# A change to a kernel

A Trainium2 kernel in Tile for eight cores. Each change is traced through the code before it is run; then its result is given, and at the end why.

## The inputs

From the reference program:

~~~python
D_MODEL = 1024
BATCH = 1
SEQ = 512
DEPTH = 1
D_MIX = D_MODEL
N_HEADS_A = 8
HEAD_DIM_A = 64
D_A = N_HEADS_A * HEAD_DIM_A
N_IDX_HEADS = 8
IDX_DIM = 32
TOPK_MAX = 256
Q_BLOCK = 128
N_HEADS_M = 4
HEAD_DIM_M = 128
D_M = N_HEADS_M * HEAD_DIM_M
CONV_K = 4
CHUNK = 64
N_GROUPS = 4
EXPERTS_PER_GROUP = 8
N_EXPERTS = N_GROUPS * EXPERTS_PER_GROUP
TOP_K_EXPERTS = 2
D_EXPERT = 256
D_PLE = 256
LN_EPS = 1e-5
NEG_BIG = -1e30
DEEPNORM_ALPHA = (2.0 * DEPTH) ** 0.25
DEEPNORM_BETA = (8.0 * DEPTH) ** -0.25
IN_SPLITS = (D_A, D_A, D_A, N_IDX_HEADS * IDX_DIM, IDX_DIM, N_IDX_HEADS, D_M, D_M, D_M, D_M, N_HEADS_M, N_HEADS_M)
D_IN_PROJ = 3 * D_A + N_IDX_HEADS * IDX_DIM + IDX_DIM + N_IDX_HEADS + 4 * D_M + 2 * N_HEADS_M
kernel_name = 'hymba_dsa_mlstm_hiermoe_deepnorm'
~~~

The reference program's inputs, by name, type and shape, before any split over the cores:

~~~text
x: bfloat16 [1, 512, 1024]
p: bfloat16 [1, 1, 512, 256]
w_in: bfloat16 [1, 1024, 3888]
b_igate: bfloat16 [1, 4]
b_fgate: bfloat16 [1, 4]
conv_w: bfloat16 [1, 4, 1024]
conv_b: bfloat16 [1, 1024]
gn_w: bfloat16 [1, 512]
w_out: bfloat16 [1, 1024, 1024]
ln1_g: bfloat16 [1, 1024]
ln1_b: bfloat16 [1, 1024]
router_group_w: bfloat16 [1, 1024, 4]
router_group_b: bfloat16 [1, 4]
router_expert_w: bfloat16 [1, 1024, 32]
router_expert_b: bfloat16 [1, 32]
expert_w_gate: bfloat16 [1, 32, 1024, 256]
expert_w_up: bfloat16 [1, 32, 1024, 256]
expert_w_down: bfloat16 [1, 32, 256, 1024]
ln2_g: bfloat16 [1, 1024]
ln2_b: bfloat16 [1, 1024]
ple_gate_w: bfloat16 [1, 1024, 1024]
ple_proj_w: bfloat16 [1, 256, 1024]
~~~

## The kernel

This version passes the check below. Parts that the changes do not touch are left out, as marked.

~~~python
import numpy as np
from concourse import mybir, bass
AF = mybir.ActivationFunctionType
OP = mybir.AluOpType
AX = mybir.AxisListType
F32 = mybir.dt.float32
I32 = mybir.dt.int32
BF = mybir.dt.bfloat16
G8 = [list(range(8))]
CORES = ("core_a", "core_b", "hbm")
BIG = float(2.0 ** 100)
ALPHA = float(2.0 ** 0.25)
EPS = 1e-5
GONE = -3.0e38
CAP = 128
def input_shard_spec():
    return {
        "p": (None, None, CORES, None),
        "gn_w": (None, CORES),
        "b_igate": (None, ("core_a", "core_b")),
        "b_fgate": (None, ("core_a", "core_b")),
        "expert_w_gate": (None, CORES, None, None),
        "expert_w_up": (None, CORES, None, None),
        "expert_w_down": (None, CORES, None, None),
    }
def _tables():
    import ml_dtypes
    bf = ml_dtypes.bfloat16
    i128 = np.arange(128)
    i512 = np.arange(512)
    caus = np.zeros((8, 128, 256), np.float32)
    for c in range(8):
        for h in range(2):
            rows = c * 64 + np.arange(64)
            keys = h * 256 + np.arange(256)
            caus[c, h * 64:(h + 1) * 64] = np.where(keys[None, :] <= rows[:, None], 0.0, -BIG)
    up = (i128[:, None] <= i128[None, :]).astype(np.float32)
    ii = np.zeros((128, 128), np.float32)
    for h in range(2):
        for g in range(2):
            ii[g * 64 + np.arange(64), h * 64 + np.arange(64)] = 1.0
    low = np.zeros((128, 128), np.float32)
    low[np.arange(64), 64 + np.arange(64)] = 1.0
    dmask = np.where(up > 0, 0.0, -BIG)
# ... lines 45 to 57 stand in the diff
    PE, V, S, P, SY = nc.tensor, nc.vector, nc.scalar, nc.gpsimd, nc.sync
    out = outs[0]
    T = {k: nc.inline_tensor(np.ascontiguousarray(v), name="tab_" + k) for k, v in _tables().items()}
    pid = SY.partition_id()
    hd = pid // 2
# ... lines 63 to 70 stand in the diff
        def ps(name="ps", dt=F32):
            return PS.tile([128, 512 if dt == F32 else 1024], dt, name=name, tag="ps")
        def ct(shape, dt, name):
            return C.tile(shape, dt, name=name, tag=tags.get(name, name))
        def big(name):
            return W.tile([128, 512], F32, name=name, tag="big", bufs=4)
        def gate(dst, src):
            P.tensor_copy(dst, src)
        def ld(dst, src, eng=None):
            (eng or SY).dma_start(out=dst, in_=src)
        eyeb = ct([128, 128], BF, "eyeb")
        ld(eyeb[:], T["eyeb"][:, :], S)
        wki = ct([128, 8, 40], BF, "wki")
        ld(wki[:], w_d[:, :, 1792:1832], S)
        xo = ct([64, 1024], BF, "xo")
# ... lines 86 to 96 stand in the diff
        V.memset(negs[:], -1.0)
        epsc = ct([128, 1], F32, "epsc")
        V.memset(epsc[:], EPS)
# ... lines 100 to 106 stand in the diff
                PE.transpose(tp[:, k * 64:(k + 1) * 64], xo[:, k * 128:(k + 1) * 128], eyeb[0:64, 0:64])
            xoT = ct([128, 8, 64], BF, "xoT")
            V.tensor_copy(xoT[:], tp[:, 0:512].rearrange("p (k t) -> p k t", k=8))
            kp = ps()
            for k in range(8):
                PE.matmul(kp[0:32, 0:64], wki[:, k, 0:32], xoT[:, k, :], start=(k == 0), stop=(k == 7))
            kso = ct([96, 64], BF, "kso")
# ... lines 114 to 124 stand in the diff
            gate(wtm[0:1, 0, 130:195:64], kso[0:1, 0:2])
            ld(wtm[:, :, 0:64], w_d[:, :, bass.ds(3368 + pid * 64, 64)])
            ld(wtm[:, :, 64:65], w_d[:, :, bass.ds(3880 + hd, 1)])
            ld(wtm[:, :, 65:66], w_d[:, :, bass.ds(3884 + hd, 1)])
# ... lines 129 to 178 stand in the diff
            for j in range(4):
                lp = ps()
                for i in range(2):
                    h = 2 * j + i
                    for f in range(2):
                        PE.matmul(lp[f * 64:(f + 1) * 64, i * 256:(i + 1) * 256], qs[:, h * 64:(h + 1) * 64],
                                  ksv[:, f * 256:(f + 1) * 256], start=True, stop=True)
                rl = big("rl")
# ... lines 187 to 227 stand in the diff
            thr = ct([128, 1], F32, "thr")
            V.reduce_max(thr[0:64, :], srev[:], axis=AX.X)
            V.tensor_copy(thr[64:128, :], thr[0:64, :])
# ... lines 231 to 242 stand in the diff
            V.scalar_tensor_tensor(w0[:], w0[:], rr[:], eqm[:], OP.is_le, OP.mult)
# ... lines 244 to 373 stand in the diff
                    PE.matmul(sp[:, f * 256:(f + 1) * 256], tb[:, 1024 + f * 128:1152 + f * 128], mk[:],
# ... lines 375 to 385 stand in the diff
            def att_b(j):
                pt = ps()
                for s in range(4):
# ... lines 389 to 397 stand in the diff
                    for s in range(4):
                        PE.matmul(op[i * 64:(i + 1) * 64, 0:64], vg[:, 2 * j + i, s, :],
                                  pTs[j][:, s * 128 + i * 64:s * 128 + (i + 1) * 64], start=(s == 0), stop=(s == 3))
                ya = yas[j] = W.tile([128, 2, 64], BF, name="ya", bufs=4)
                S.copy(ya[:, 0, :], op[:, 0:64])
                V.tensor_sub(ya[:, 1, :], op[:, 0:64], ya[:, 0, :])
            def att_d(j):
                for l in range(2):
                    for n in range(2):
                        PE.matmul(mx[n * 64:(n + 1) * 64, :], yas[j][:, l, :], wouta[:, j, n * 512:(n + 1) * 512],
                                  start=False, stop=(j == 3 and l == 1))
            def mix_m(rs):
                for R in rs:
# ... lines 411 to 455 stand in the diff
            ld(rwb[:, :, 4:36], ins["router_expert_w"][0].rearrange("(k p) n -> p k n", p=128))
            rbb = ct([64, 36], BF, "rbb")
            ld(rbb[:, 0:4], ins["router_group_b"][:, :].to_broadcast([64, 4]))
            ld(rbb[:, 4:36], ins["router_expert_b"][:, :].to_broadcast([64, 32]))
            gbc = ct([128, 2, 8], BF, "gbc")
            ld(gbc[:, 0, :], ins["ln1_g"][0].rearrange("(k p) -> p k", p=128))
            ld(gbc[:, 1, :], ins["ln1_b"][0].rearrange("(k p) -> p k", p=128))
            gate(wgu[0:1, :, 0, 256:257], ymr[0:1, 0:4, 0:1])
            for e in range(4):
                ld(wgu[:, e, :, 256:512], ins["expert_w_up"][0, e].rearrange("(k p) f -> p k f", p=128))
            wed = ct([128, 4, 2, 1024], BF, "wed")
            gate(wed[0:1, :, 0, 0:1], ymr[0:1, 0:4, 0:1])
            for e in range(4):
# ... lines 469 to 500 stand in the diff
        def ln_stats(stats_src, mv):
            ls = W.tile([128, 2, 6], F32, name="ls")
            for i, s_ in enumerate(stats_src):
                V.bn_stats(ls[:, i, :], s_)
            V.bn_aggr(mv[:, 0:2], ls[:, 0:len(stats_src), :])
            V.scalar_tensor_tensor(mv[:, 1:2], mv[:, 0:1], mv[:, 0:1], mv[:, 1:2], OP.mult, OP.add)
            pp = ps()
            PE.matmul(pp[:, 0:2], pair, mv[:, 0:2], start=True, stop=True)
            V.tensor_copy(mv[:, 2:4], pp[:, 0:2])
            V.scalar_tensor_tensor(mv[:, 4:5], mv[:, 2:3], mv[:, 2:3], mv[:, 3:4], OP.mult, OP.subtract)
            S.activation(mv[:, 5:6], mv[:, 4:5], AF.Ln, bias=epsc[:], scale=-1.0)
            S.activation(mv[:, 5:6], mv[:, 5:6], AF.Exp, scale=-0.5)
        u1 = ct([128, 512], F32, "u1")
        V.scalar_tensor_tensor(u1[:], xh[:], ALPHA, mx[:], OP.mult, OP.add)
        mv1 = ct([128, 8], F32, "mv1")
        ln_stats([u1[:]], mv1)
        u1p = ps()
        for j in range(4):
            PE.transpose(u1p[:, j * 128:(j + 1) * 128], u1[:, j * 128:(j + 1) * 128], eye)
        u1T = ct([128, 4, 2, 64], F32, "u1T")
        S.copy(u1T[:], u1p[:].rearrange("p (j n t) -> p j n t", j=4, n=2))
        rl_ = ps()
        for n in range(2):
            for j in range(4):
                PE.matmul(rl_[0:64, 0:36], u1T[:, j, n, :], rwg[:, 0, n * 4 + j, :], start=(n == 0 and j == 0),
                          stop=(n == 1 and j == 3))
        x1 = ct([128, 512], F32, "x1")
        x1b = ct([128, 512], BF, "x1b")
        V.scalar_tensor_tensor(u1[:], u1[:], mv1[:, 2:3], lnb[:, 0, :], OP.subtract, OP.mult)
        V.scalar_tensor_tensor(x1b[:], u1[:], mv1[:, 5:6], lnb[:, 1, :], OP.mult, OP.add)
        xg = ct([128, 8, 512], BF, "xg")
        with tc.collective(replica_groups=G8, shared_outs=[xg[:]], sems=1) as cc:
            inc = cc.remote_dma_broadcast_einops(xg[:], x1b[:].rearrange_multi_partition("(j q) f -> j q f", q=16),
                                                 remote_sem=cc.sems[0], repeat="R j q f -> S (R q) j f")
            cc.wait_inc(cc.sems[0], inc, acquire=[xg[:]])
# ... lines 536 to 572 left out
        with tc.collective(replica_groups=G8, shared_outs=[cmb[:]], sems=1) as cc:
            inc = cc.remote_dma_broadcast_einops(cmb[:], cb[:].rearrange_multi_partition("(j q) e -> j q e", q=16),
                                                 remote_sem=cc.sems[0], rearrange="R j q (S e) -> S (R q) j e")
            cc.wait_inc(cc.sems[0], inc, acquire=[cmb[:]])
# ... lines 577 to 579 left out
        wpg = ct([128, 8, 1024], BF, "wpg")
# ... lines 581 to 587 left out
        PE.matmul(rkp[:, 0:16], upo[:, 0:128], ind[:].rearrange("p b e -> p (b e)"), start=True, stop=False,
                  skip_group_check=True)
# ... lines 590 to 599 left out
        def expert_pass(p, ysd):
            rkb = ct([128, 4, 4], BF, "rkb")
            V.tensor_scalar(rkb[:], rk[:], float(p * CAP), None, OP.subtract)
            Gm = ct([128, 4, 4, CAP], BF, "Gm")
            Gc = ct([128, 4, 4, CAP], BF, "Gc")
# ... lines 605 to 609 left out
            xgT = ct([128, 8, 4 * CAP], BF, "xgT")
            for k in range(8):
                gp = ps("gat")
                n, kk = k // 4, k % 4
# ... lines 614 to 620 left out
            Sm = ct([128, 4, 4, 128], BF, "Sm")
            def smt(e):
                tp_ = ps("tp", BF)
# ... lines 624 to 641 left out
            ye = ct([128, 4, 1024], BF, "ye")
# ... lines 643 to 656 left out
            for n in range(2):
                for b in range(4):
# ... lines 659 to 661 left out
                    dst = ysd[:, n * 4 + b, :]
# ... lines 663 to 668 left out
        ysd = ct([128, 8, 512], BF, "ysd")
# ... lines 670 to 677 left out
        yr = ct([128, 8, 512], BF, "yr")
        with tc.collective(replica_groups=G8, shared_outs=[yr[:]], sems=1) as cc:
            inc = cc.remote_dma_broadcast_einops(yr[:].rearrange_multi_partition("(j q) r f -> j q r f", q=16), ysd[:],
                                                 remote_sem=cc.sems[0], rearrange="R (S q) j f -> S j q R f")
            cc.wait_inc(cc.sems[0], inc, acquire=[yr[:]])
# ... lines 683 to 692 left out
        for R in range(8):
            PE.matmul(ysum[:], eyeb[:], yr[:, R, :], start=(R == 0), stop=(R == 7))
        u2 = ct([128, 512], F32, "u2")
# ... lines 696 to 698 left out
        x2 = ct([128, 512], F32, "x2")
# ... lines 700 to 719 left out
        fin = ct([128, 8, 512], BF, "fin")
        with tc.collective(replica_groups=G8, shared_outs=[fin[:]], sems=1) as cc:
            inc = cc.remote_dma_broadcast_einops(fin[:], fo[:], remote_sem=cc.sems[0], repeat="R p f -> S p R f")
            cc.wait_inc(cc.sems[0], inc, acquire=[fin[:]])
# ... lines 724 to 726 left out
~~~

## The check

Each version is built for the chip and then run in the instruction-level simulator with its race detector on. The run must end, and the outputs must be finite and agree with the reference within bounds. A version can fail by a data race, a semaphore race, a deadlock, NaN or inf, wrong values, a read of memory that it has not written, or a refusal by the build. The simulator fills memory that was never written with NaN and refuses most reads of bytes that still belong to an earlier tile. Tile gives a tile its slot at its first write; tiles of one tag take their slots in the order in which the code first writes them, while other ready work may be reordered; a deadlock over slots is found when the kernel is built.

## Change 1, to the kernel above

~~~diff
--- before.py
+++ after.py
@@ -45,13 +45,13 @@
     iota = np.broadcast_to(1.0 + i128[None, :], (128, 128))
     half = (i128[:, None] < 64)
     tb = np.concatenate([up, np.ones((128, 384)), ii, low, dmask, iota, ii * half, ii * (1 - half)], axis=1)
-    slopes = 8.0 * 2.0 ** (-np.arange(1, 9))
+    slopes = 2.0 ** (-np.arange(1, 9))
     al = np.zeros((2, 1024), np.float32)
     al[:, 0:512] = np.repeat(slopes, 64)[None, :]
     al[0, 512:] = (i512 // 8) * 8
     al[1, 512:] = i512 % 8
     return dict(caus=caus.astype(bf), tb=tb.astype(bf), al=al.astype(bf),
-                tf=np.concatenate([np.eye(128), 0.5 * ii], axis=1).astype(np.float32),
+                tf=np.concatenate([np.eye(128), 0.5 * ii, up], axis=1).astype(np.float32),
                 eyeb=np.eye(128).astype(bf))
 def kernel(tc, ins, outs):
     nc = tc.nc
@@ -63,8 +63,8 @@
     oth = pid + 1 - (pid % 2) * 2
     x_d = ins["x"][0]
     w_d = ins["w_in"][0].rearrange("(k p) n -> p k n", p=128)
-    tags = {"xg": "xt", "xgT": "xT", "ysd": "kg", "fin": "vg", "wpg": "woutm", "ye": "wT", "Gm": "wtm", "Gc": "wm",
-            "Sm": "tok", "u2": "qk", "yr": "widx", "wouta": "widx", "x1": "qpl", "x2": "xo", "u1T": "wqk"}
+    tags = {"xg": "vg", "xgT": "xT", "ysd": "kg", "fin": "vg", "wpg": "woutm", "ye": "wT", "Gm": "wtm", "Gc": "wm",
+            "Sm": "tok", "u2": "qk", "yr": "widx", "wouta": "widx", "x1": "kf", "x2": "xo", "u1T": "wqk"}
     with tc.sbuf_pool(name="c", bufs=1) as C, tc.sbuf_pool(name="w", bufs=2) as W, \
             tc.psum_pool(name="ps", bufs=8) as PS, \
             nc.allow_non_contiguous_dma(reason="small per-head columns"):
@@ -86,11 +86,11 @@
         ld(xo[:], x_d[bass.ds(pid * 64, 64), :])
         widx = ct([128, 8, 256], BF, "widx")
         ld(widx[:], w_d[:, :, 1536:1792])
-        xt = ct([128, 4, 1024], BF, "xt")
-        for b in range(4):
-            ld(xt[:, b, :], x_d[b * 128:(b + 1) * 128, :])
         caus = ct([128, 256], BF, "caus")
         ld(caus[:], T["caus"][bass.ds(pid, 1), :, :].rearrange("o p s -> (o p) s"))
+        wqk = ct([128, 8, 128], BF, "wqk")
+        ld(wqk[:, :, 0:64], w_d[:, :, bass.ds(512 + pid * 64, 64)])
+        ld(wqk[:, :, 64:128], w_d[:, :, bass.ds(pid * 64, 64)])
         ones = ct([1, 128], F32, "ones")
         V.memset(ones[:], 1.0)
         negs = ct([1, 128], F32, "negs")
@@ -100,7 +100,16 @@
         hm = ct([128, 1], F32, "hm")
         V.memset(hm[0:64, :], 0.0)
         V.memset(hm[64:128, :], -1.0)
-        with tc.manual_schedule(engines={mybir.EngineType.PE, mybir.EngineType.Activation}):
+        srt = ct([128, 136], F32, "srt")
+        V.memset(srt[:, 0:1], BIG)
+        tok = ct([128, 4, 260], F32, "tok")
+        P.memset(tok[:, :, 258:259], 1.0)
+        zrow = ct([1, 512], F32, "zrow")
+        P.memset(zrow[:], 0.0)
+        onef = ct([128, 128], F32, "onef")
+        P.memset(onef[:], 1.0)
+        ET = mybir.EngineType
+        with tc.manual_schedule(engines={ET.PE, ET.Activation, ET.DVE, ET.Pool}):
             S.preload_act_table_set("natural_log_exp_and_others")
             tp = ps("tp", BF)
             for k in range(8):
@@ -114,11 +123,22 @@
             S.copy(kso[0:32, :], kp[0:32, 0:64])
             V.tensor_copy(kso[64:96, :], kp[0:32, 0:64])
             V.tensor_sub(kso[32:64, :], kp[0:32, 0:64], kso[0:32, :])
-            wqk = ct([128, 8, 128], BF, "wqk")
-            gate(wqk[0:1, 0, 0:1], kso[0:1, 0:1])
-            gate(wqk[0:1, 0, 64:65], kso[0:1, 0:1])
-            ld(wqk[:, :, 0:64], w_d[:, :, bass.ds(512 + pid * 64, 64)])
-            ld(wqk[:, :, 64:128], w_d[:, :, bass.ds(pid * 64, 64)])
+            ks = ct([96, 8, 64], BF, "ks")
+            xT = ct([128, 8, 512], BF, "xT")
+            with tc.collective(replica_groups=G8, shared_outs=[xT[:], ks[:]], sems=2) as cc:
+                i0 = cc.remote_dma_broadcast_einops(xT[:].rearrange("p k (r t) -> p k r t", r=8), xoT[:], remote_sem=cc.sems[0],
+                                                    repeat="R p k t -> S p k R t")
+                i1 = cc.remote_dma_broadcast_einops(ks[:], kso[:], remote_sem=cc.sems[1], repeat="R p t -> S p R t")
+                cc.wait_inc(cc.sems[0], i0, acquire=[xT[:]])
+                cc.wait_inc(cc.sems[1], i1, acquire=[ks[:]])
+            wm = ct([128, 8, 256], BF, "wm")
+            gate(wm[0:1, 0, 0:129:128], kso[0:1, 0:2])
+            ld(wm[:, :, 0:128], w_d[:, :, bass.ds(1832 + hd * 128, 128)])
+            ld(wm[:, :, 128:256], w_d[:, :, bass.ds(2344 + hd * 128, 128)])
+            cwb = ct([128, 2, 5], BF, "cwb")
+            for i in range(2):
+                ld(cwb[:, i, 0:4], ins["conv_w"][0][:, bass.ds(i * 512 + hd * 128, 128)].rearrange("j p -> p j"))
+                ld(cwb[:, i, 4:5], ins["conv_b"][:, bass.ds(i * 512 + hd * 128, 128)].rearrange("o p -> p o"))
             wtm = ct([128, 8, 258], BF, "wtm")
             gate(wtm[0:1, 0, 0:66:65], kso[0:1, 0:2])
             gate(wtm[0:1, 0, 64:67:2], kso[0:1, 0:2])
@@ -129,50 +149,40 @@
             ld(wtm[:, :, 66:130], w_d[:, :, bass.ds(1024 + pid * 64, 64)])
             ld(wtm[:, :, 130:194], w_d[:, :, bass.ds(2856 + pid * 64, 64)])
             ld(wtm[:, :, 194:258], w_d[:, :, bass.ds(2856 + oth * 64, 64)])
-            wm = ct([128, 8, 256], BF, "wm")
-            gate(wm[0:1, 0, 0:129:128], kso[0:1, 0:2])
-            ld(wm[:, :, 0:128], w_d[:, :, bass.ds(1832 + hd * 128, 128)])
-            ld(wm[:, :, 128:256], w_d[:, :, bass.ds(2344 + hd * 128, 128)])
+            bif = ct([128, 2], BF, "bif")
+            ld(bif[:, 0:1], ins["b_igate"][:, :].to_broadcast([128, 1]))
+            ld(bif[:, 1:2], ins["b_fgate"][:, :].to_broadcast([128, 1]))
+            tf = ct([128, 384], F32, "tf")
+            ld(tf[:], T["tf"][:, :])
+            eye, pair, upf = tf[:, 0:128], tf[:, 128:256], tf[:, 256:384]
             tb = ct([128, 1280], BF, "tb")
             gate(tb[0:1, 0:1], kso[0:1, 0:1])
             ld(tb[:], T["tb"][:, :])
             upo, onesb, ii, low = tb[:, 0:512], tb[:, 128:256], tb[:, 512:640], tb[:, 640:768]
             dmask, iota = tb[:, 768:896], tb[:, 896:1024]
-            tf = ct([128, 256], F32, "tf")
-            ld(tf[:], T["tf"][:, :])
-            eye, pair = tf[:, 0:128], tf[:, 128:256]
             al = ct([2, 1024], BF, "al")
             ld(al[:], T["al"][:, :])
-            cwb = ct([128, 2, 5], BF, "cwb")
-            for i in range(2):
-                ld(cwb[:, i, 0:4], ins["conv_w"][0][:, bass.ds(i * 512 + hd * 128, 128)].rearrange("j p -> p j"))
-                ld(cwb[:, i, 4:5], ins["conv_b"][:, bass.ds(i * 512 + hd * 128, 128)].rearrange("o p -> p o"))
-            bif = ct([128, 2], BF, "bif")
-            ld(bif[:, 0:1], ins["b_igate"][:, :].to_broadcast([128, 1]))
-            ld(bif[:, 1:2], ins["b_fgate"][:, :].to_broadcast([128, 1]))
             gnb = ct([128, 64], BF, "gnb")
             ld(gnb[:], ins["gn_w"][:, :].to_broadcast([128, 64]))
-            ks = ct([96, 8, 64], BF, "ks")
-            with tc.collective(replica_groups=G8, shared_outs=[ks[:]], sems=1) as cc:
-                inc = cc.remote_dma_broadcast_einops(ks[:], kso[:], remote_sem=cc.sems[0], repeat="R p t -> S p R t")
-                cc.wait_inc(cc.sems[0], inc, acquire=[ks[:]])
-            wp = ps()
-            for i in range(2):
-                for k in range(8):
-                    PE.matmul(wp[i * 64:(i + 1) * 64, 0:8], xoT[:, k, :], wki[:, k, 32:40], start=(k == 0), stop=(k == 7))
+            qs = ct([96, 512], BF, "qs")
             wsel = ct([128, 8], F32, "wsel")
-            V.tensor_copy(wsel[:], wp[:, 0:8])
             qp = ps()
-            for h in range(8):
-                for k in range(8):
-                    PE.matmul(qp[0:32, h * 64:(h + 1) * 64], widx[:, k, h * 32:(h + 1) * 32], xoT[:, k, :],
-                              start=(k == 0), stop=(k == 7))
-            qs = ct([96, 512], BF, "qs")
-            S.copy(qs[0:32, :], qp[0:32, :])
-            V.tensor_sub(qs[64:96, :], qp[0:32, :], qs[0:32, :])
-            V.tensor_copy(qs[32:64, :], qs[0:32, :])
-            cb2 = ct([128, 256], BF, "cb2")
-            P.tensor_scalar(cb2[:], caus[:], -BIG, None, OP.add)
+            for g in range(2):
+                for h in range(4 * g, 4 * g + 4):
+                    for k in range(8):
+                        PE.matmul(qp[0:32, h * 64:(h + 1) * 64], widx[:, k, h * 32:(h + 1) * 32], xoT[:, k, :],
+                                  start=(k == 0), stop=(k == 7))
+                if g == 0:
+                    wp = ps()
+                    for i in range(2):
+                        for k in range(8):
+                            PE.matmul(wp[i * 64:(i + 1) * 64, 0:8], xoT[:, k, :], wki[:, k, 32:40], start=(k == 0), stop=(k == 7))
+                q_ = slice(g * 256, (g + 1) * 256)
+                S.copy(qs[0:32, q_], qp[0:32, q_])
+                V.tensor_sub(qs[64:96, q_], qp[0:32, q_], qs[0:32, q_])
+                V.tensor_copy(qs[32:64, q_], qs[0:32, q_])
+                if g == 0:
+                    V.tensor_copy(wsel[:], wp[:, 0:8])
             sc0 = ct([128, 256], F32, "sc0")
             sc1 = ct([128, 256], F32, "sc1")
             ksv = ks[:].rearrange("p r t -> p (r t)")
@@ -187,41 +197,205 @@
                 S.activation(rl[:], lp[:], AF.Relu)
                 for i in range(2):
                     h = 2 * j + i
-                    V.scalar_tensor_tensor(sc0[:], rl[:, i * 256:(i + 1) * 256], wsel[:, h:h + 1],
-                                           caus[:] if h == 0 else sc0[:], OP.mult, OP.add)
-            xT = ct([128, 8, 512], BF, "xT")
-            for kk in range(4):
-                tp = ps("tp", BF)
-                for k in range(2):
-                    for b in range(4):
-                        PE.transpose(tp[:, k * 512 + b * 128:k * 512 + (b + 1) * 128],
-                                     xt[:, b, (2 * kk + k) * 128:(2 * kk + k + 1) * 128], eyeb[:])
-                dst = xT[:, 2 * kk:2 * kk + 2, :]
-                src = tp[:].rearrange("p (k t) -> p k t", k=2)
-                if kk % 2:
-                    S.copy(dst, src)
-                else:
-                    V.tensor_copy(dst, src)
+                    if h == 1:
+                        V.tensor_scalar(sc1[:], rl[:, 256:512], wsel[:, 1:2], None, OP.mult)
+                    else:
+                        acc = sc1 if i else sc0
+                        V.scalar_tensor_tensor(acc[:], rl[:, i * 256:(i + 1) * 256], wsel[:, h:h + 1],
+                                               caus[:] if h == 0 else acc[:], OP.mult, OP.add)
+            V.tensor_add(sc0[:], sc0[:], sc1[:])
+            cb2 = ct([128, 256], BF, "cb2")
+            P.tensor_scalar(cb2[:], caus[:], -BIG, None, OP.add)
+            w0 = ct([128, 256], F32, "w0")
+            state = [0, sc0]
+            def topk(n):
+                for r in range(state[0], state[0] + n):
+                    cur = state[1]
+                    V.max(srt[:, 1 + 8 * r:9 + 8 * r], cur[:])
+                    if r < 15:
+                        nxt = sc1 if r % 2 == 0 else w0
+                        V.match_replace(nxt[:], srt[:, 1 + 8 * r:9 + 8 * r], cur[:], GONE)
+                        state[1] = nxt
+                state[0] += n
+            def xk(k):
+                return xT[:, k, :]
             ap_ = ps()
             for k in range(8):
-                PE.matmul(ap_[:], wqk[:, k, :], xT[:, k, :], start=(k == 0), stop=(k == 7))
-            khl = ct([128, 512], BF, "khl")
-            qpl = ct([128, 2, 512], BF, "qpl")
-            S.copy(khl[0:64, :], ap_[0:64, :])
-            S.copy(qpl[64:128, 0, :], ap_[64:128, :])
-            V.tensor_sub(khl[64:128, :], ap_[0:64, :], khl[0:64, :])
-            V.tensor_sub(qpl[64:128, 1, :], ap_[64:128, :], qpl[64:128, 0, :])
-            P.tensor_copy(qpl[0:64], qpl[64:128])
-            srt = ct([128, 136], F32, "srt")
-            V.memset(srt[:, 0:1], BIG)
-            w0 = ct([128, 256], F32, "w0")
-            cur = sc0
-            for r in range(16):
-                V.max(srt[:, 1 + 8 * r:9 + 8 * r], cur[:])
-                if r < 15:
-                    nxt = sc1 if r % 2 == 0 else w0
-                    V.match_replace(nxt[:], srt[:, 1 + 8 * r:9 + 8 * r], cur[:], GONE)
-                    cur = nxt
+                PE.matmul(ap_[:], wqk[:, k, :], xk(k), start=(k == 0), stop=(k == 7))
+            kf = ct([64, 512], F32, "kf")
+            qf = ct([64, 512], F32, "qf")
+            S.copy(kf[:], ap_[0:64, :])
+            S.mul(qf[:], ap_[64:128, :], 0.125)
+            kg = ct([64, 8, 512], F32, "kg")
+            qr = ct([64, 8, 64], F32, "qr")
+            cw = ct([128, 2, 5], F32, "cw")
+            P.tensor_copy(cw[:], cwb[:])
+            with tc.collective(replica_groups=G8, shared_outs=[kg[:], qr[:]], sems=2) as cc:
+                i0 = cc.remote_dma_broadcast_einops(kg[:], kf[:], remote_sem=cc.sems[0], repeat="R p s -> S p R s")
+                i1 = cc.remote_dma_broadcast_einops(qr[:], qf[:], remote_sem=cc.sems[1], rearrange="R p (S t) -> S p R t")
+                cc.wait_inc(cc.sems[0], i0, acquire=[kg[:]])
+                cc.wait_inc(cc.sems[1], i1, acquire=[qr[:]])
+            qk = ct([128, 2, 512], F32, "qk")
+            bf2 = ct([128, 3], F32, "bf2")
+            zps = []
+            for i in range(2):
+                zp = ps()
+                zps.append(zp)
+                for k in range(8):
+                    PE.matmul(zp[:], wm[:, k, i * 128:(i + 1) * 128], xk(k), start=(k == 0), stop=(k == 7))
+            tpps = []
+            for b in range(4):
+                tpp = ps()
+                tpps.append(tpp)
+                for k in range(8):
+                    PE.matmul(tpp[:, 0:258], xT[:, k, b * 128:(b + 1) * 128], wtm[:, k, :], start=(k == 0), stop=(k == 7))
+            cvs = []
+            def conv(i):
+                zp = zps[i]
+                cv = big("cv")
+                cvs.append(cv)
+                S.activation(cv[:], zp[:], AF.Identity, bias=cw[:, i, 4:5], scale=cw[:, i, 3:4])
+                for j in range(1, 4):
+                    tap = W.tile([128, 512], F32, name="tap", tag="pr", bufs=3)
+                    S.activation(tap[:, 0:512 - j], zp[:, 0:512 - j], AF.Identity, scale=cw[:, i, 3 - j:4 - j])
+                    P.tensor_add(cv[:, j:], cv[:, j:], tap[:, 0:512 - j])
+            conv(0)
+            topk(8)
+            P.tensor_copy(bf2[:, 0:2], bif[:])
+            P.tensor_scalar(bf2[:, 2:3], bif[:, 1:2], -1.0, None, OP.mult)
+            for b in range(4):
+                S.copy(tok[:, b, 0:258], tpps[b][:, 0:258])
+            ig = ct([128, 4], F32, "ig")
+            fa = ct([128, 4], F32, "fa")
+            gl = ct([128, 2, 4], F32, "gl")
+            P.tensor_scalar(ig[:], tok[:, :, 64], bf2[:, 0:1], None, OP.add)
+            S.activation(fa[:], tok[:, :, 65], AF.Abs, bias=bf2[:, 1:2])
+            S.activation(fa[:], fa[:], AF.Exp, scale=-1.0)
+            S.activation(gl[:, 1, :], tok[:, :, 65], AF.Relu, bias=bf2[:, 2:3], scale=-1.0)
+            S.activation(gl[:, 0, :], fa[:], AF.Ln, bias=1.0)
+            vg = ct([128, 8, 4, 64], F32, "vg")
+            with tc.collective(replica_groups=G8, shared_outs=[vg[:]], sems=1) as cc:
+                i2 = cc.remote_dma_broadcast_einops(vg[:], tok[:, :, 66:130], remote_sem=cc.sems[0], repeat="R p b c -> S p R b c")
+                cc.wait_inc(cc.sems[0], i2, acquire=[vg[:]])
+            conv(1)
+            acp = ps()
+            for l in (1, 0):
+                PE.matmul(acp[:, 0:4], upf, gl[:, l, :], start=(l == 1), stop=False, skip_group_check=True)
+                for b in range(3):
+                    PE.matmul(acp[:, b + 1:4], onef[:], gl[:, l, b:b + 1].to_broadcast([128, 3 - b]), start=False,
+                              stop=False, skip_group_check=True)
+            PE.matmul(acp[:, 0:4], eye, ig[:], start=False, stop=True, skip_group_check=True)
+            cols = ct([128, 8], F32, "cols")
+            S.copy(cols[:, 0:4], acp[:, 0:4])
+            arow_p = ps()
+            for b in range(4):
+                PE.matmul(arow_p[0:1, b * 128:(b + 1) * 128], cols[:, b:b + 1], eye, start=True, stop=True)
+            mrow = ct([1, 512], F32, "mrow")
+            V.tensor_tensor_scan(mrow[:], arow_p[0:1, :], zrow[:], 0.0, OP.max, OP.max)
+            topk(8)
+            sps = []
+            def att_qk(j):
+                sp = ps("att")
+                sps.append(sp)
+                for i in range(2):
+                    PE.matmul(sp[i * 64:(i + 1) * 64, :], qr[:, 2 * j + i, :], kg[:, 2 * j + i, :], start=True,
+                              stop=False, skip_group_check=True)
+                PE.matmul(sp[:], al[:, j * 128:(j + 1) * 128], al[:, 512:1024], start=False, stop=False, skip_group_check=True)
+            att_qk(0)
+            colp = ps()
+            for b in range(4):
+                PE.matmul(colp[:, b:b + 1], mrow[:, b * 128:(b + 1) * 128], ones[:, 0:1], start=True, stop=True)
+            mb, md = ps("mb"), ps("md")
+            PE.matmul(md[:], negs[:, :], mrow[:], start=True, stop=False, skip_group_check=True)
+            PE.matmul(md[:].rearrange("p (b t) -> p b t", b=4), eyeb[:], dmask.unsqueeze(1).to_broadcast([128, 4, 128]),
+                      start=False, stop=True, skip_group_check=True)
+            PE.matmul(mb[:], negs[:, :], mrow[:], start=True, stop=True)
+            for i in range(2):
+                S.activation(qk[:, i, :], cvs[i][:], AF.Silu)
+            so = ct([128, 4, 64], F32, "so")
+            S.activation(so[:], tok[:, :, 0:64], AF.Tanh, scale=0.5)
+            S.preload_act_table_set("natural_log_exp_and_others")
+            S.copy(cols[:, 4:8], colp[:, 0:4])
+            fl = ct([128, 4], F32, "fl")
+            P.tensor_sub(fl[:], cols[:, 0:4], ig[:])
+            P.tensor_sub(fl[:], fl[:], cols[:, 4:8])
+            S.activation(fl[:], fl[:], AF.Exp)
+            wT = ct([128, 4, 512], F32, "wT")
+            for b in range(4):
+                n = 512 - b * 128
+                D = big("D")
+                S.activation(D[:, 0:128], md[:, b * 128:(b + 1) * 128], AF.Exp, bias=cols[:, b:b + 1])
+                if b < 3:
+                    S.activation(D[:, 128:n], mb[:, (b + 1) * 128:512], AF.Exp, bias=cols[:, b:b + 1])
+                sp = ps()
+                PE.matmul(sp[:, 0:n], qk[:, 1, b * 128:(b + 1) * 128], qk[:, 0, b * 128:], start=True, stop=True)
+                S.copy(wT[:, b, b * 128:], sp[:, 0:n])
+                P.tensor_mul(wT[:, b, b * 128:], wT[:, b, b * 128:], D[:, 0:n])
+            gnh = ct([128, 64], F32, "gnh")
+            P.tensor_scalar(gnh[:], gnb[:], 0.5, None, OP.mult)
+            P.tensor_scalar(fl[:], fl[:], float(128.0 ** 0.5), None, OP.mult)
+            wouta = ct([128, 4, 1024], BF, "wouta")
+            gate(wouta[0:1, 0, 0:1], vg[0:1, 0, 0, 0:1])
+            ld(wouta[:], ins["w_out"][0][0:512, :].rearrange("(r p) n -> p r n", p=128))
+            woutm = ct([128, 8, 1024], BF, "woutm")
+            for i in range(2):
+                gate(woutm[i * 64:i * 64 + 1, 0, 0:1], vg[0:1, 0, 0, 0:1])
+            for i in range(2):
+                ld(woutm[i * 64:i * 64 + 64], ins["w_out"][0][512:1024, :].rearrange("(r p) n -> p r n", p=64))
+            xh = ct([128, 512], BF, "xh")
+            lnb = ct([128, 4, 512], BF, "lnb")
+            for n in range(2):
+                ld(xh[n * 64:n * 64 + 64, :], x_d[bass.ds(pid * 64, 64), n * 512:n * 512 + 512])
+                for i, nm in enumerate(("ln1_g", "ln1_b", "ln2_g", "ln2_b")):
+                    ld(lnb[n * 64:n * 64 + 64, i, :], ins[nm][:, n * 512:n * 512 + 512].to_broadcast([64, 512]))
+            wgu = ct([128, 4, 8, 512], BF, "wgu")
+            gate(wgu[0:1, :, 0, 0:1], vg[0:1, 0, 0:4, 0:1])
+            for e in range(4):
+                ld(wgu[:, e, :, 0:256], ins["expert_w_gate"][0, e].rearrange("(k p) f -> p k f", p=128))
+            P.tensor_scalar(so[:], so[:], 1.0, None, OP.add)
+            P.tensor_mul(so[:], so[:], gnh[:].unsqueeze(1).to_broadcast([128, 4, 64]))
+            att_qk(1)
+            ym = ct([128, 4, 64], F32, "ym")
+            dn = ct([128, 4], F32, "dn")
+            gs = ct([128, 3, 4], F32, "gs")
+            junk = ct([128, 128], F32, "junk")
+            hps = []
+            for b in range(4):
+                if b % 2 == 0:
+                    hp2 = ps("hp2")
+                hp = hp2[:, (b % 2) * 256:(b % 2) * 256 + 129]
+                hps.append(hp)
+                for s in range(b + 1):
+                    PE.matmul(hp[:, 0:129], wT[:, s, b * 128:(b + 1) * 128], tok[:, s, 130:259], start=(s == 0), stop=(s == b))
+                S.activation(junk[:], hp[:, 0:128], AF.Copy, accum_out=gs[:, 0, b:b + 1])
+                S.activation(dn[:, b:b + 1], hp[:, 128:129], AF.Abs)
+            att_qk(2)
+            P.tensor_scalar(gs[:, 1, :], gs[:, 0, :], -1.0 / 128, None, OP.mult)
+            for b in range(4):
+                S.activation(junk[:], hps[b][:, 0:128], AF.Square, bias=gs[:, 1, b:b + 1], accum_out=gs[:, 2, b:b + 1])
+            P.tensor_tensor(dn[:], dn[:], fl[:], OP.max)
+            P.tensor_mul(dn[:], dn[:], dn[:])
+            P.tensor_scalar(dn[:], dn[:], 128.0 * EPS, None, OP.mult)
+            P.tensor_add(dn[:], dn[:], gs[:, 2, :])
+            S.activation(dn[:], dn[:], AF.Ln, scale=1.0 / 128)
+            S.activation(dn[:], dn[:], AF.Exp, scale=-0.5)
+            P.tensor_mul(gs[:, 1, :], gs[:, 1, :], dn[:])
+            for b in range(4):
+                S.activation(ym[:, b, :], hps[b][:, 0:64], AF.Identity, bias=gs[:, 1, b:b + 1], scale=dn[:, b:b + 1])
+            P.tensor_mul(ym[:], ym[:], so[:])
+            yt = ps()
+            for b in range(4):
+                PE.transpose(yt[0:64, b * 128:(b + 1) * 128], ym[:, b, :], eye)
+            yst = ct([128, 512], BF, "yst")
+            ytf = ct([64, 512], F32, "ytf")
+            S.copy(yst[0:64, :], yt[0:64, :])
+            S.copy(ytf[:], yt[0:64, :])
+            P.tensor_sub(yst[64:128, :], ytf[:], yst[0:64, :])
+            ymr = ct([128, 8, 64], BF, "ymr")
+            with tc.collective(replica_groups=G8, shared_outs=[ymr[:]], sems=1) as cc:
+                inc = cc.remote_dma_broadcast_einops(ymr[:], yst[:], remote_sem=cc.sems[0], rearrange="R p (S t) -> S p R t")
+                cc.wait_inc(cc.sems[0], inc, acquire=[ymr[:]])
+            att_qk(3)
             srev = ct([64, 129], F32, "srev")
             V.tensor_copy(srev[:], srt[64:128, 128::-1])
             V.tensor_tensor(srev[:], srev[:], srt[0:64, 0:129], OP.min)
@@ -231,12 +405,12 @@
             gtm = ct([128, 256], BF, "gtm")
             eqm = ct([128, 256], BF, "eqm")
             cnt = ct([128, 2], BF, "cnt")
+            V.tensor_scalar(eqm[:], sc0[:], thr[:], None, OP.is_equal, OP.add, accum_out=cnt[:, 1:2])
             V.tensor_scalar(gtm[:], sc0[:], thr[:], None, OP.is_gt, OP.add, accum_out=cnt[:, 0:1])
-            V.tensor_scalar(eqm[:], sc0[:], thr[:], None, OP.is_equal, OP.add, accum_out=cnt[:, 1:2])
+            V.tensor_tensor_scan(w0[:], eqm[:], eqm[:], 0.0, OP.add, OP.max)
             oth_c = ct([128, 2], F32, "oth_c")
             V.tensor_copy(oth_c[0:64, :], cnt[64:128, :])
             V.tensor_copy(oth_c[64:128, :], cnt[0:64, :])
-            V.tensor_tensor_scan(w0[:], eqm[:], eqm[:], 0.0, OP.add, OP.max)
             rr = ct([128, 1], F32, "rr")
             V.scalar_tensor_tensor(rr[:], oth_c[:, 1:2], hm[:], oth_c[:, 0:1], OP.mult, OP.subtract)
             V.scalar_tensor_tensor(rr[:], rr[:], 128.0, cnt[:, 0:1], OP.add, OP.subtract)
@@ -244,130 +418,7 @@
             V.tensor_add(w0[:], w0[:], gtm[:])
             mk = ct([128, 256], BF, "mk")
             V.scalar_tensor_tensor(mk[:], w0[:], BIG, cb2[:], OP.mult, OP.add)
-            sps = []
-            def att_qk(j):
-                sp = ps("att")
-                sps.append(sp)
-                for i in range(2):
-                    for l in range(2):
-                        PE.matmul(sp[i * 64:(i + 1) * 64, :], qr[:, l, 2 * j + i, :], kg[:, 2 * j + i, :], start=(l == 0),
-                                  stop=False, skip_group_check=True)
-                PE.matmul(sp[:], al[:, j * 128:(j + 1) * 128], al[:, 512:1024], start=False, stop=False, skip_group_check=True)
-            kg = ct([128, 8, 512], BF, "kg")
-            qr = ct([128, 2, 8, 64], BF, "qr")
-            with tc.collective(replica_groups=G8, shared_outs=[kg[:], qr[:]], sems=2) as cc:
-                i0 = cc.remote_dma_broadcast_einops(kg[:], khl[:], remote_sem=cc.sems[0], repeat="R p s -> S p R s")
-                i1 = cc.remote_dma_broadcast_einops(qr[:], qpl[:], remote_sem=cc.sems[1], rearrange="R p l (S t) -> S p l R t")
-                cc.wait_inc(cc.sems[0], i0, acquire=[kg[:]])
-                cc.wait_inc(cc.sems[1], i1, acquire=[qr[:]])
-            cw = ct([128, 2, 5], F32, "cw")
-            P.tensor_copy(cw[:], cwb[:])
-            qk = ct([128, 2, 512], F32, "qk")
-            cvs = []
-            for i in range(2):
-                zp = ps()
-                for k in range(8):
-                    PE.matmul(zp[:], wm[:, k, i * 128:(i + 1) * 128], xT[:, k, :], start=(k == 0), stop=(k == 7))
-                cv = big("cv")
-                S.activation(cv[:], zp[:], AF.Identity, bias=cw[:, i, 4:5], scale=cw[:, i, 3:4])
-                for j in range(1, 4):
-                    tap = W.tile([128, 512], F32, name="tap", tag="pr", bufs=3)
-                    S.activation(tap[:, 0:512 - j], zp[:, 0:512 - j], AF.Identity, scale=cw[:, i, 3 - j:4 - j])
-                    P.tensor_add(cv[:, j:], cv[:, j:], tap[:, 0:512 - j])
-                cvs.append(cv)
-            tok = ct([128, 4, 260], F32, "tok")
-            P.memset(tok[:, :, 258:259], 1.0)
-            for b in range(4):
-                tpp = ps()
-                for k in range(8):
-                    PE.matmul(tpp[:, 0:258], xT[:, k, b * 128:(b + 1) * 128], wtm[:, k, :], start=(k == 0), stop=(k == 7))
-                S.copy(tok[:, b, 0:258], tpp[:, 0:258])
-            ig = ct([128, 4], F32, "ig")
-            nlf = ct([128, 4], F32, "nlf")
-            fg = ct([128, 4], F32, "fg")
-            fa = ct([128, 4], F32, "fa")
-            V.tensor_scalar(fg[:], tok[:, :, 65], bif[:, 1:2], None, OP.add)
-            S.activation(fa[:], fg[:], AF.Abs)
-            S.activation(fa[:], fa[:], AF.Exp, scale=-1.0)
-            S.activation(fa[:], fa[:], AF.Ln, bias=1.0)
-            V.tensor_scalar(fg[:], fg[:], 0.0, -1.0, OP.min, OP.mult)
-            V.tensor_add(nlf[:], fg[:], fa[:])
-            nih = ct([128, 2, 4], BF, "nih")
-            V.tensor_copy(nih[:, 0, :], nlf[:])
-            V.tensor_sub(nih[:, 1, :], nlf[:], nih[:, 0, :])
-            V.tensor_scalar(ig[:], tok[:, :, 64], bif[:, 0:1], None, OP.add)
-            att_qk(0)
-            att_qk(1)
-            acp = ps()
-            for l in range(2):
-                PE.matmul(acp[:, 0:4], upo[:, 0:128], nih[:, l, :], start=(l == 0), stop=False, skip_group_check=True)
-            for b in range(3):
-                for l in range(2):
-                    PE.matmul(acp[:, b + 1:4], onesb, nih[:, l, b:b + 1].to_broadcast([128, 3 - b]), start=False,
-                              stop=(b == 2 and l == 1), skip_group_check=True)
-            cols = ct([128, 8], F32, "cols")
-            V.tensor_add(cols[:, 0:4], acp[:, 0:4], ig[:])
-            arow_p = ps()
-            for b in range(4):
-                PE.matmul(arow_p[0:1, b * 128:(b + 1) * 128], cols[:, b:b + 1], eye, start=True, stop=True)
-            zrow = ct([1, 512], F32, "zrow")
-            P.memset(zrow[:], 0.0)
-            mrow = ct([1, 512], F32, "mrow")
-            V.tensor_tensor_scan(mrow[:], arow_p[0:1, :], zrow[:], 0.0, OP.max, OP.max)
-            att_qk(2)
-            att_qk(3)
-            colp = ps()
-            for b in range(4):
-                PE.matmul(colp[:, b:b + 1], mrow[:, b * 128:(b + 1) * 128], ones[:, 0:1], start=True, stop=True)
-            V.tensor_copy(cols[:, 4:8], colp[:, 0:4])
-            for i in range(2):
-                S.activation(qk[:, i, :], cvs[i][:], AF.Silu)
-            vg = ct([128, 8, 4, 64], F32, "vg")
-            with tc.collective(replica_groups=G8, shared_outs=[vg[:]], sems=1) as cc:
-                i2 = cc.remote_dma_broadcast_einops(vg[:], tok[:, :, 66:130], remote_sem=cc.sems[0], repeat="R p b c -> S p R b c")
-                cc.wait_inc(cc.sems[0], i2, acquire=[vg[:]])
-            wouta = ct([128, 4, 1024], BF, "wouta")
-            gate(wouta[0:1, 0, 0:1], qr[0:1, 0, 0, 0:1])
-            ld(wouta[:], ins["w_out"][0][0:512, :].rearrange("(r p) n -> p r n", p=128))
-            woutm = ct([128, 8, 1024], BF, "woutm")
-            for i in range(2):
-                gate(woutm[i * 64:i * 64 + 1, 0, 0:1], qr[0:1, 0, 0, 0:1])
-            for i in range(2):
-                ld(woutm[i * 64:i * 64 + 64], ins["w_out"][0][512:1024, :].rearrange("(r p) n -> p r n", p=64))
-            xh = ct([128, 512], BF, "xh")
-            lnb = ct([128, 4, 512], BF, "lnb")
-            for n in range(2):
-                ld(xh[n * 64:n * 64 + 64, :], x_d[bass.ds(pid * 64, 64), n * 512:n * 512 + 512])
-                for i, nm in enumerate(("ln1_g", "ln1_b", "ln2_g", "ln2_b")):
-                    ld(lnb[n * 64:n * 64 + 64, i, :], ins[nm][:, n * 512:n * 512 + 512].to_broadcast([64, 512]))
-            wgu = ct([128, 4, 8, 512], BF, "wgu")
-            gate(wgu[0:1, :, 0, 0:1], qr[0:1, 0, 0:4, 0:1])
-            for e in range(4):
-                ld(wgu[:, e, :, 0:256], ins["expert_w_gate"][0, e].rearrange("(k p) f -> p k f", p=128))
-            so = ct([128, 4, 64], F32, "so")
-            S.activation(so[:], tok[:, :, 0:64], AF.Tanh, scale=0.5)
-            S.preload_act_table_set("natural_log_exp_and_others")
-            gnh = ct([128, 64], F32, "gnh")
-            P.tensor_scalar(gnh[:], gnb[:], 0.5, None, OP.mult)
-            P.tensor_scalar(so[:], so[:], 1.0, None, OP.add)
-            P.tensor_mul(so[:], so[:], gnh[:].unsqueeze(1).to_broadcast([128, 4, 64]))
-            fl = ct([128, 4], F32, "fl")
-            P.tensor_sub(fl[:], cols[:, 0:4], ig[:])
-            P.tensor_sub(fl[:], fl[:], cols[:, 4:8])
-            S.activation(fl[:], fl[:], AF.Exp)
-            P.tensor_scalar(fl[:], fl[:], float(128.0 ** 0.5), None, OP.mult)
-            wT = ct([128, 4, 512], F32, "wT")
-            for b in range(4):
-                n = 512 - b * 128
-                nm = ps("nm")
-                PE.matmul(nm[:, 0:n], negs[:, :], mrow[:, b * 128:512], start=True, stop=False, skip_group_check=True)
-                PE.matmul(nm[:, 0:128], eyeb[:], dmask, start=False, stop=True, skip_group_check=True)
-                D = big("D")
-                S.activation(D[:, 0:n], nm[:, 0:n], AF.Exp, bias=cols[:, b:b + 1])
-                sp = ps()
-                PE.matmul(sp[:, 0:n], qk[:, 1, b * 128:(b + 1) * 128], qk[:, 0, b * 128:], start=True, stop=True)
-                V.tensor_mul(wT[:, b, b * 128:], sp[:, 0:n], D[:, 0:n])
-            prs, dgs, pTs, yas = {}, {}, {}, {}
+            prs, dgs, pTs, yas, sts = {}, {}, {}, {}, {}
             def att_m(j):
                 sp = sps[j]
                 for f in range(2):
@@ -375,11 +426,12 @@
                               start=False, stop=True, skip_group_check=True)
             def att_a(j):
                 sp = sps[j]
-                st = W.tile([128, 4], F32, name="st", bufs=4)
-                V.reduce_max(st[:, 0:1], sp[:], axis=AX.X)
-                V.tensor_scalar(st[:, 0:1], st[:, 0:1], -0.125, None, OP.mult)
+                st = sts[j] = W.tile([128, 4], F32, name="st", bufs=4)
+                V.reduce_max(st[:, 0:1], sp[:], axis=AX.X, negate=True)
                 pr = prs[j] = W.tile([128, 512], F32, name="pr", tag="pr", bufs=3)
-                S.activation(pr[:], sp[:], AF.Exp, bias=st[:, 0:1], scale=0.125, accum_out=st[:, 1:2])
+                S.activation(pr[:], sp[:], AF.Exp, bias=st[:, 0:1], accum_out=st[:, 1:2])
+            def att_n(j):
+                st = sts[j]
                 V.reciprocal(st[:, 1:2], st[:, 1:2])
                 dg = dgs[j] = W.tile([128, 128], F32, name="dg", bufs=3)
                 V.tensor_scalar(dg[:], eye, st[:, 1:2], None, OP.mult)
@@ -389,9 +441,9 @@
                     PE.matmul(pt[:, s * 128:(s + 1) * 128], prs[j][:, s * 128:(s + 1) * 128], dgs[j][:], start=True, stop=True)
                 pT = pTs[j] = big("pT")
                 if j % 2:
+                    V.tensor_copy(pT[:], pt[:])
+                else:
                     S.copy(pT[:], pt[:])
-                else:
-                    V.tensor_copy(pT[:], pt[:])
             def att_c(j):
                 op = ps()
                 for i in range(2):
@@ -411,45 +463,6 @@
                     for n in range(2):
                         PE.matmul(mx[n * 64:(n + 1) * 64, :], ymr[:, R, :], woutm[:, R, n * 512:(n + 1) * 512], start=(R == 0),
                                   stop=False)
-            for j in range(4):
-                att_m(j)
-            att_a(0)
-            att_a(1)
-            ym = ct([128, 4, 64], F32, "ym")
-            dn = ct([128, 4], F32, "dn")
-            mv4 = ct([128, 4, 2], F32, "mv4")
-            hps = []
-            for b in range(4):
-                if b % 2 == 0:
-                    hp2 = ps("hp2")
-                hp = hp2[:, (b % 2) * 256:(b % 2) * 256 + 129]
-                hps.append(hp)
-                for s in range(b + 1):
-                    PE.matmul(hp[:, 0:129], wT[:, s, b * 128:(b + 1) * 128], tok[:, s, 130:259], start=(s == 0), stop=(s == b))
-                S.activation(dn[:, b:b + 1], hp[:, 128:129], AF.Abs)
-                bs = W.tile([128, 6], F32, name="bs", bufs=4)
-                V.bn_stats(bs[:], hp[:, 0:128])
-                V.bn_aggr(mv4[:, b, :], bs[:])
-            V.tensor_max(dn[:], dn[:], fl[:])
-            V.tensor_mul(dn[:], dn[:], dn[:])
-            V.scalar_tensor_tensor(dn[:], dn[:], EPS, mv4[:, :, 1], OP.mult, OP.add)
-            S.activation(dn[:], dn[:], AF.Ln)
-            S.activation(dn[:], dn[:], AF.Exp, scale=-0.5)
-            for b in range(4):
-                V.tensor_scalar(ym[:, b, :], hps[b][:, 0:64], mv4[:, b, 0:1], dn[:, b:b + 1], OP.subtract, OP.mult)
-            P.tensor_mul(ym[:], ym[:], so[:])
-            att_b(0)
-            att_a(2)
-            yt = ps()
-            for b in range(4):
-                PE.transpose(yt[0:64, b * 128:(b + 1) * 128], ym[:, b, :], eye)
-            yst = ct([128, 512], BF, "yst")
-            S.copy(yst[0:64, :], yt[0:64, :])
-            V.tensor_sub(yst[64:128, :], yt[0:64, :], yst[0:64, :])
-            ymr = ct([128, 8, 64], BF, "ymr")
-            with tc.collective(replica_groups=G8, shared_outs=[ymr[:]], sems=1) as cc:
-                inc = cc.remote_dma_broadcast_einops(ymr[:], yst[:], remote_sem=cc.sems[0], rearrange="R p (S t) -> S p R t")
-                cc.wait_inc(cc.sems[0], inc, acquire=[ymr[:]])
             rwb = ct([128, 8, 36], BF, "rwb")
             gate(rwb[0:1, 0, 0:5:4], ymr[0:1, 0, 0:2])
             ld(rwb[:, :, 0:4], ins["router_group_w"][0].rearrange("(k p) n -> p k n", p=128))
@@ -469,32 +482,40 @@
                 ld(wed[:, e], ins["expert_w_down"][0, e].rearrange("(k p) f -> p k f", p=128))
             po = ct([64, 256], BF, "po")
             ld(po[:], ins["p"][0, 0])
+            for j in range(4):
+                att_m(j)
+            att_a(0)
+            att_a(1)
+            att_n(0)
+            att_b(0)
+            att_a(2)
+            att_n(1)
+            mx = ps("mx")
+            mix_m(range(4))
             att_b(1)
             att_a(3)
             att_c(0)
-            mx = ps("mx")
-            mix_m(range(4))
+            mix_m(range(4, 8))
+            att_n(2)
             att_b(2)
             att_c(1)
-            mix_m(range(4, 8))
+            att_d(0)
+            att_n(3)
             att_b(3)
-            att_d(0)
+            att_d(1)
             att_c(2)
-            att_d(1)
+            att_d(2)
             att_c(3)
-            att_d(2)
             att_d(3)
         gf = ct([128, 2, 8], F32, "gf")
         P.tensor_copy(gf[:], gbc[:])
         rwg = ct([128, 2, 8, 36], F32, "rwg")
         for i in range(2):
             P.tensor_mul(rwg[:, i], rwb[:], gf[:, i, :].unsqueeze(2).to_broadcast([128, 8, 36]))
-        onef = ct([128, 64], F32, "onef")
-        P.memset(onef[:], 1.0)
         rcp = ps()
         for i in range(2):
             for k in range(8):
-                PE.matmul(rcp[0:64, i * 36:(i + 1) * 36], onef[:], rwg[:, i, k, :], start=(k == 0), stop=(k == 7))
+                PE.matmul(rcp[0:64, i * 36:(i + 1) * 36], onef[:, 0:64], rwg[:, i, k, :], start=(k == 0), stop=(k == 7))
         rcs = ct([64, 72], F32, "rcs")
         V.tensor_copy(rcs[:, 0:36], rcp[0:64, 0:36])
         V.tensor_add(rcs[:, 36:72], rcp[0:64, 36:72], rbb[:])
~~~

### Trace

1. The diff in order.
- Tables: `slopes` loses its factor 8; `tf` grows to 384 columns with `up`.
- `tags`: `xg` moves to "vg", `x1` to "kf".
- `xt` and its loads go. `wqk` loads early without gates. `srt`, `tok` ones, `zrow`, `onef` [128,128] are set before the block. DVE and Pool join `manual_schedule`.
- `xT` is filled by a collective from `xoT`, together with `ks`; loads are reordered.
- `qp` is built in two halves; `sc1` becomes a second accumulator; top-k becomes `topk(8)` twice.
- `khl`/`qpl` become fp32 `kf`/`qf` on 64 partitions; `kg`, `qr` follow.
- The mLSTM part moves up and partly onto ScalarE and Pool, with `md`, `mb`, `gl`, `gs`, `ytf`.
- Attention: scale 1, `negate=True`, `att_n` split off, new interleaving, same tag "ps".

2. Is `xT` complete and in token order? The send is `xoT[:]` of [128,8,64] under "R p k t -> S p k R t" into `xT` seen as "p k (r t) -> p k r t" with r=8. Core 0 fills columns 0..63, core 3 columns 192..255, core 7 columns 448..511. Each core loaded rows `pid * 64`, so the columns are the token order. `cc.wait_inc(cc.sems[0], i0, acquire=[xT[:]])` precedes `ap_`. `ks` has its own semaphore, so the two streams cannot fill each other's count.

3. Does the half split of `qp` spoil a group or collide in its bank? Head 4 opens with `start=True` and clears bits, not data, in quadrant 0; the groups of heads 0 to 3 have ended by then. The g=0 reads share that bank with the g=1 writes, and Tile orders same-bank pairs of two engines. PE at h=4 waits for `V.tensor_sub(qs[64:96, q_], ...)`, which needs only `S.copy`. `wp` is written before h=4, so `wsel` does not wait on anything later.

4. Index scores: h=0 starts `sc0` from `caus`; h=1 writes `sc1` by `tensor_scalar` before any read; h=3, 5, 7 add to it, and the sum goes to `sc0`. Masked entries stay exactly -2^100, because an addend far under 2^77 vanishes. In `topk`, r=0 writes `sc1`, r=7 writes `w0`, r=8 reads `w0` and writes `sc1`, r=14 writes `sc1`, r=15 only takes the max into `srt[:, 121:129]`. `sc0` survives for `thr`.

5. Score scaling: `S.mul(qf[:], ap_[64:128, :], 0.125)` and slopes 1/2 to 1/256 replace the old 8 × slope and exp scale 0.125. The exp bias is now the negated maximum, with no 0.125. These agree, and the slopes are exact in bf16. `qr[:, 2j+i, :]` and `kg[:, 2j+i, :]` contract over 64 fp32 rows, where the old form had hi/lo halves. `start=True` for i=0 and i=1 hits quadrants 0-1 and 2-3 separately, so neither clears the other. The `al` matmul then adds.

6. Gates: `gl[:, 1]` = relu(-tok - b), with `bf2[:, 2:3]` = -b and scale -1; `gl[:, 0]` = ln(1+exp(-|f|)). Their sum is the old `nlf`. In `acp` the first matmul is l=1, the one with `start=(l == 1)`; l=0, the three block sums and `eye`×`ig` add. b=0 adds to columns 1..3, b=2 to column 3. `upf` is `tf[:, 256:384]`, written by the load of the whole table. `bf2` is written on Pool ahead of `ig` and ahead of the ScalarE uses.

7. `D`: b=0 takes `md[:, 0:128]` and `mb[:, 128:512]`, n=512; b=2 takes `mb[:, 384:512]` into `D[:, 128:256]`; b=3 only `md`. The widths match. `md` receives `negs`×`mrow` with start, then the mask on all four blocks.

8. Norm: `gs[:, 0]` is the sum, `gs[:, 1]` = -mean, `gs[:, 2]` the summed square about the mean. ln((128·EPS·dn² + gs2)/128) is the log of var + EPS·dn², and Exp at -0.5 gives the old factor. `ym` = hp·dn - mean·dn. Pool's operands (`dn`, `fl`, `gs`, `ytf`, `yst`, `wT`, `D`, `tap`) all lie in SBUF; the PSUM reads here are ScalarE's, so the ban on GpSimd in PSUM (Trainium skill, PSUM page) holds.

9. Does the longer fixed order lock over PSUM slots? Eight slots. `ap_`, `zp0`, `zp1`, `tpp0..3` make 7, after the `lp` tiles are freed by ScalarE's relus. `zp0` goes with `conv(0)`, the `tpp` tiles with the `tok` copies, `zp1` with `conv(1)`. A strict ring would give `att_qk(1)` the slot of the still live first score tile, ten tiles after it. The old code kept its first score tile across more than eight allocations too (`acp` through the four `nm`/`sp` pairs), and slots come from a free pool, so that is no cycle. At the yt step: att0, att1, att2, two `hp2`, `yt` make 6; att3 makes 7, and the `hp2` tiles and `yt` are freed by ScalarE before `pt`. Later: four score tiles, `pt0`, `mx`, `pt1`, `op0` would be 8 without any release, and att0 is released by its exp.

10. Can the DVE and Pool orders close a cycle? DVE puts the `mrow` scan between the two `topk(8)` calls; `arow_p` needs `acp`, `ig`, `gl` and the ScalarE copy of `cols`, none of which needs the second `topk`. On ScalarE, `S.copy(cols[:, 4:8], colp)` waits for `mrow`, behind only the scan. `fl` goes Pool, ScalarE, then the four Pool multiplies free `D`. In the tail DVE runs max 0, max 1, dg 0, max 2, dg 1, the `pT` 1 copy, max 3; the exp for j=3 needs `pr` 0, freed by `att_b(0)`, which needs only dg 0. Pool's gates on `vg` and `ymr` follow the producing work of those sends (the `tok` copies on ScalarE, `tensor_sub(yst...)` on Pool). No cycle. The tag "big" holds `cv` 0 and 1 until Silu, which precedes all `D`.

11. Tags: `vg`, `xg`, `fin` are each 8192 bytes and used one after another; `vg` ends with `att_c(3)`, before `x1b` exists locally. A peer's write into a busy slot is held by the collective's ready signal. The lines of `expert_pass` that read `xg` are partly left out. `kg` (16384) holds `ysd` (8192); `kf` (2048) holds `x1`.

12. Space: gone are `xt` 8192, `khl` 1024, `qpl` 2048; added are 8192 for `kg`, 4096 for `kf`/`qf`, 2048 for `ytf`, 512 each for `tf` and `junk`, 256 for `onef`. Net growth is about 4.3 KiB. The printed names sum to roughly 200,000 bytes of about 212,800; some tiles are left out, so the total stays open.

13. Tail: `mix_m(range(4))` starts `mx`, `mix_m(range(4, 8))` ends ahead of `att_d(0)`; `ya` 0 comes from `att_c(0)` before it. `onef[:, 0:64]` serves `rcp` as before.

14. Weighing: no fault followed from a printed line. The riskiest new access is the PE read of the remotely written `xT`, closed by its `wait_inc` with acquire; the fixed four-engine order is next, closed by the counts in steps 9 and 10. Remaining doubt lies in unseen space and builder checks. The forecast is a pass.

Verdict before the run: it passes the check (chance of passing: 77 in 100).

### Result

The version was refused by the build.

~~~text
AssertionError: tensor_tensor on nc.gpsimd: max with in0 dt.float32, in1 dt.float32 and out dt.float32 has no Pool-engine datapath: with a floating-point out the Pool engine runs only pow, or add, subtract and mult on floating-point inputs (neuron-cc: NCC_IBIR766 "the Pool engine only supports pow/add/subtract/mult for float TensorTensor", or NCC_IXCG966 / NCC_IXCG083 when in0 is a 32- or 64-bit integer); use nc.vector.tensor_tensor
~~~

## Trying a fix

The message refuses a float32 `max` issued by `nc.gpsimd`: with a floating-point output, the Pool engine's tensor_tensor runs only pow, add, subtract and mult. `P` is `nc.gpsimd`, and `dn` and `fl` are both F32. The change turned `V.tensor_max(dn[:], dn[:], fl[:])` into `P.tensor_tensor(dn[:], dn[:], fl[:], OP.max)`. Step 8 of the trace placed these operands in SBUF but did not test the operation itself. The other two-tensor operations printed on `P` add, subtract or multiply, so this is the only such line. A repair must supply the same maximum before `dn` is squared. VectorE did so before the change. Only this operation returns there; the rest of the normalisation can stay on Pool and ScalarE.

~~~diff
--- before.py
+++ after.py
@@ -374,5 +374,5 @@
             for b in range(4):
                 S.activation(junk[:], hps[b][:, 0:128], AF.Square, bias=gs[:, 1, b:b + 1], accum_out=gs[:, 2, b:b + 1])
-            P.tensor_tensor(dn[:], dn[:], fl[:], OP.max)
+            V.tensor_max(dn[:], dn[:], fl[:])
             P.tensor_mul(dn[:], dn[:], dn[:])
             P.tensor_scalar(dn[:], dn[:], 128.0 * EPS, None, OP.mult)
~~~

VectorE ran this maximum before the change, so the refusal goes. DVE's fixed order gains one wait, after the second `topk(8)` and before `srev`. The `hp` matmuls and `fl` behind it need DVE only up to the `mrow` scan, so no cycle follows. No tile or slot is added. The build stopped at this call, so a later refusal, a PSUM slot deadlock or a space overrun may still be hidden; that is the main doubt. Chance of passing: 72 in 100.

The patched version was refused by the build.

~~~text
ValueError: Not enough space for pool "w" with 20.75 kb per partition, max_allocated=0 in MemoryType.SB. There was 19.8125 kb per partition left
Pool allocated at kernel.py:68
~~~

### A second try, on top of the first

The first fault is gone: the `max` refusal no longer shows, and a space refusal that it hid has appeared. Pool `w` needs 20.75 KiB per partition and 19.8125 are left, so 960 bytes are missing. Pool `c` grew: `kg` by 8192, `kf` and `qf` 4096, `ytf` 2048, `tf` and `junk` 512 each, `onef` 256, against 11264 freed with `xt`, `khl` and `qpl`. That is 4352 net, before small tiles; step 12 left the total open. The repair must free 960 bytes. `ytf` and `zrow` each hold 512 float32 values, 2048 bytes. The `mrow` scan is the only reader of `zrow`, long before `ytf` is written. A shared tag recovers 2048 bytes and involves no send buffer.

~~~diff
--- before.py
+++ after.py
@@ -65,5 +65,6 @@
     w_d = ins["w_in"][0].rearrange("(k p) n -> p k n", p=128)
     tags = {"xg": "vg", "xgT": "xT", "ysd": "kg", "fin": "vg", "wpg": "woutm", "ye": "wT", "Gm": "wtm", "Gc": "wm",
-            "Sm": "tok", "u2": "qk", "yr": "widx", "wouta": "widx", "x1": "kf", "x2": "xo", "u1T": "wqk"}
+            "Sm": "tok", "u2": "qk", "yr": "widx", "wouta": "widx", "x1": "kf", "x2": "xo", "u1T": "wqk",
+            "ytf": "zrow"}
     with tc.sbuf_pool(name="c", bufs=1) as C, tc.sbuf_pool(name="w", bufs=2) as W, \
             tc.psum_pool(name="ps", bufs=8) as PS, \
~~~

With 2048 bytes back, 21.8125 KiB remain for the 20.75 that `w` asks for. The new wait is ScalarE's write of `ytf` on the DVE scan, which already feeds `mrow`, `colp`, `D` and `ym` before `yt`, so it closes no cycle. The order of first writes stays `zrow`, then `ytf`. Slot deadlocks, races and values have still not been reached by any run, and that keeps the doubt. Chance of passing: 75 in 100.

The patched version passed the check.

The run confirms that both refusals are gone; the patched version was not run on a chip. The patch cures both faults for the check. It gives up the Pool placement of one maximum, so DVE now waits for `dn` ahead of `srev`, and it gives up the separate slot of `ytf`. The second edit was not run without the first. The second try calls the `mrow` scan the only reader of `zrow`; the printed lines show no other, but some lines are left out. No other printed Pool line needs the first mend.

## Why change 1 failed

The rule that decides comes from the first message: the Pool engine's two-tensor form with a floating-point output has only pow, add, subtract and mult. The assertion falls when the instruction is made, ahead of slots and space. Before the change `V.tensor_max` stood on VectorE, which that rule does not concern.

The runs then showed a second fault. All SBUF pools share one budget per partition. A pool with `bufs=1` whose tiles give no `bufs=` of their own takes one slot for each tag, of the size of its largest tile, however short the tiles' lives are. In the first patched version `c` left less than `w` asks for. Before the change `kg` took 8192 bytes instead of 16384, and no `kf`, `qf` or `ytf` existed, which outweighs `xt`, `khl` and `qpl`, so both pools fitted.

On a chip. The build refuses this version, so no program exists and nothing reaches a chip.

The trace in hindsight. Step 8 went wrong by omission. It closed Pool's operands on memory alone, and the operation of each Pool instruction was never checked. The diff shows `V.tensor_max` removed and `P.tensor_tensor(..., OP.max)` added, an engine change with a new opcode on Pool. Step 14 is false for the same reason: it says that no fault followed from a printed line, and the first fault is a printed line.

Step 12 has the growth right. Its listed items sum to 4352 bytes. It omits small tiles: the new `gl`, `bf2` and `gs` (92 bytes before padding) and the removed `nih`, `nlf`, `fg`, `mv4` and `bs` (176 bytes). `qr` keeps 2048 bytes per partition. What it lacked was the full total, which it left open, and the second message shows that the two pools together did not fit. With a growth of 4352 bytes and an open total, a free tag for one of the new 2048-byte tiles was worth looking for. Step 14 kept its doubt for unseen space and builder checks, and the two faults are one of each.

Step 9 miscounts one distance. After `att_qk(0)` come `colp`, `mb`, `md` and four `sp` tiles, so the tile of `att_qk(1)` is the eighth after the first score tile, not the tenth. The slip does not decide the case: the patched version, with the same PSUM tiles in the same order, passed.

To carry over. When a change moves an elementwise instruction from VectorE to GpSimd, check the ALU operation with its dtypes as well as the operands' memory: with a floating-point output, the two-tensor form there takes only pow, or add, subtract and mult on floating-point inputs, so max is refused. When it also adds tiles and the space total stays open, look for tiles whose use does not overlap with that of the new ones, so that they can share a tag; the slot takes the size of the larger.
